# A change to a kernel

A Trainium2 kernel in raw Bass. Each change is traced through the code before it is run; then its result is given, and at the end why.

## The inputs

From the reference program:

~~~python
D_MODEL = 1024
BATCH = 1
SEQ = 512
DEPTH = 1
DEC_BATCH = 8
DEC_SEQ = 1
PAST_LEN = 1024
PAGE_SIZE = 128
MIX_WIDTH = D_MODEL
H_M = 4
MIX_M = MIX_WIDTH // 2
DH_M = MIX_M // H_M
H_A = 4
MIX_A = MIX_WIDTH - MIX_M
DH_A = MIX_A // H_A
H_IDX = 4
D_IDX = 64
TOPK_MAX = 256
N_MEM = 256
H_C = 4
DH_C = D_MODEL // H_C
D_FF = ((8 * D_MODEL // 3 + 127) // 128) * 128
CONV_W = 3
CHUNK = 128
Q_BLOCK = 128
ROPE_THETA = 10000.0
EPS = 1e-6
N_IN = 4 * MIX_M + 2 * H_M + 3 * MIX_A + H_IDX * D_IDX + D_IDX + H_IDX
kernel_name = 'hymba_mlstm_dsa_memxattn_convffn_step'
~~~

The reference program's inputs, by name, type and shape:

~~~text
x_prompt: float32 [1, 512, 1024]
x_sample: float32 [8, 1, 1024]
mem_prompt: float32 [1, 256, 1024]
cache_k: float32 [1, 80, 128, 4, 128]
cache_v: float32 [1, 80, 128, 4, 128]
cache_idx_k: float32 [1, 80, 128, 64]
cache_mem_k: float32 [1, 8, 256, 4, 256]
cache_mem_v: float32 [1, 8, 256, 4, 256]
state_mlstm_c: float32 [1, 8, 4, 128, 128]
state_mlstm_n: float32 [1, 8, 4, 128]
state_mlstm_m: float32 [1, 8, 4]
state_conv: float32 [1, 8, 2, 5632]
page_table: int32 [8, 8]
norm_mix: float32 [1, 1024]
w_in: float32 [1, 1024, 3916]
b_if: float32 [1, 8]
mlstm_norm: float32 [1, 512]
q_norm: float32 [1, 128]
k_norm: float32 [1, 128]
w_out: float32 [1, 1024, 1024]
norm_cross: float32 [1, 1024]
norm_mem: float32 [1, 1024]
w_cq: float32 [1, 1024, 1024]
w_ck: float32 [1, 1024, 1024]
w_cv: float32 [1, 1024, 1024]
w_co: float32 [1, 1024, 1024]
cq_norm: float32 [1, 256]
ck_norm: float32 [1, 256]
norm_ffn: float32 [1, 1024]
w_up: float32 [1, 1024, 5632]
conv_w: float32 [1, 3, 5632]
conv_b: float32 [1, 5632]
w_down: float32 [1, 2816, 1024]
~~~

## The kernel

This version passes the check below. Parts that the changes do not touch are left out, as marked.

~~~python
import numpy as np
from contextlib import ExitStack
import concourse.bass as bass
from concourse import mybir
F32 = mybir.dt.float32
F32R = mybir.dt.float32r
I32 = mybir.dt.int32
U32 = mybir.dt.uint32
ALU = mybir.AluOpType
ACT = mybir.ActivationFunctionType
AX = mybir.AxisListType.X
P = 128
D = 1024
KT = D // P
SEQ = 512
NTT = SEQ // P
B = 8
T = SEQ + B
HALF = T // 2
H = 4
# ... lines 21 to 24 left out
DFF = 2816
NFT = DFF // P
# ... lines 27 to 31 left out
NMEM = 256
# ... lines 33 to 48 left out
    for half in (DH // 2, D_IDX // 2):
        inv = (np.float32(10000.0) ** (-np.arange(half, dtype=np.float32) / np.float32(half))).astype(np.float32)
        ang = pos[:, None] * inv[None, :]
        out.append(np.stack([np.cos(ang), np.sin(ang)], axis=1).astype(np.float32))
    return out
def build(nc, A, O, last_stage=99):
    with ExitStack() as ctx:
        sems = {}
        def sem(name):
            sems[name] = ctx.enter_context(nc.semaphore(name))
            return sems[name]
# ... lines 60 to 71 left out
        ident = sb("ident", [P, P])
# ... lines 73 to 76 left out
        rowsel = sb("rowsel", [B, B, P])
# ... lines 78 to 83 left out
        gains = sb("gains", [P, 82])
        cwrows = sb("cwrows", [2 * NFT, 3, P])
        cw = sb("cw", [P, 3, 2 * NFT])
# ... lines 87 to 95 left out
        G_MIX, G_CROSS, G_MEM, G_FFN, G_CQ, G_ML, G_CB = 0, 8, 16, 24, 32, 34, 38
        R0 = cursor[0]
        def reg(name, shape, at, dt=F32):
            return nc.alloc_sbuf_tensor_at(name, shape, dt, offset=R0 + 4 * at)
# ... lines 100 to 141 left out
        PS = ctx.enter_context(nc.psum_tensor("PS", [P, 8, 512], F32))
        PJ = [PS[:, 0:2, :], PS[:, 2:4, :]]
        TA, TB, XA, XB = (PS[:, b, :] for b in (4, 5, 6, 7))
        consts_in, x_in_s = sem("consts_in"), sem("x_in_s")
        consts_made, vec_ready = sem("consts_made"), sem("vec_ready")
        raw_full = [sem("raw_full0"), sem("raw_full1")]
        hi_full = [sem("hi_full0"), sem("hi_full1")]
        split_full = [sem("split_full0"), sem("split_full1")]
        w_used = [sem("w_used0"), sem("w_used1")]
        out_free = [sem("out_free0"), sem("out_free1")]
        xT_turned, xT_ready, sq_ready, sq_used = sem("xT_turned"), sem("xT_ready"), sem("sq_ready"), sem("sq_used")
        rstd_ready, hs_ready, nhi_ready, nlo_ready = (
            sem("rstd_ready"), sem("hs_ready"), sem("nhi_ready"), sem("nlo_ready"))
        v_step, a_step = sem("v_step"), sem("a_step")
        bank_full = [sem(f"bank{b}_full") for b in range(4)]
        bank_read = [sem(f"bank{b}_read") for b in range(4)]
        BANKS = [TA, TB, XA, XB]
        filled, taken = [0] * 4, [0] * 4
        def pe_bank(pe, b):
            if filled[b]:
                pe.wait_ge(bank_read[b], filled[b])
            filled[b] += 1
            return BANKS[b]
        def rd_bank(eng, b):
            taken[b] += 1
            eng.wait_ge(bank_full[b], taken[b])
            return BANKS[b]
        count = {}
        def signal(eng, ins, s):
            count[s.name] = count.get(s.name, 0) + 1
            ins.then_inc(s, 1)
            eng.wait_ge(s, count[s.name])
        def S(ins, s=None):
# ... lines 175 to 180 stand in the diff
        BASE0 = (N_IN + 1) // 2
        def pe_product(s, out, m, kt, hi, lo, first=True, last=True, k0=0, ks=None):
            for k in ks or range(kt):
                for j, (w, x) in enumerate(((whi, hi), (whi, lo), (wlo, hi))):
                    for half in range(2):
                        ins = nc.tensor.matmul(out[0:m, half, 0:HALF], w[:, s, k, 0:m],
                                               x[:, k0 + k, half * HALF:(half + 1) * HALF],
                                               start=(first and k == 0 and j == 0),
                                               stop=(last and k == kt - 1 and j == 2))
            return ins
        def pe_sumsq(pe, stage, k, squares, width):
            pe.wait_ge(sq_ready, KT * stage + k + 1)
            w = width // 2
            for half in range(2):
                bank = pe_bank(pe, half) if k == 0 else BANKS[half]
                ins = nc.tensor.matmul(bank[:, 0:w], ones[:], squares[:, k % 2, half * w:(half + 1) * w],
                                       start=(k == 0), stop=(k == KT - 1))
            ins.then_inc(sq_used, 1)
        def act_rstd(act, stage, out, width, n):
            act.wait_ge(sq_used, KT * (stage + 1))
            w = width // 2
            for half in range(2):
                S(nc.scalar.activation(out[:, half * w:(half + 1) * w], BANKS[half][:, 0:w], ACT.Ln, bias=epsc[:],
                                       scale=1.0 / n), bank_read[half])
            S(nc.scalar.activation(out[:, 0:width], out[:, 0:width], ACT.Exp, scale=-0.5), rstd_ready)
        def vec_norm(dve, stage, src, r, g0, h, width, lo=None):
            hi, lo = (ahi, alo) if lo is None else lo
            dve.wait_ge(rstd_ready, stage + 1)
            for k in range(KT + 1):
# ... lines 210 to 214 left out
                if k:
                    dve.wait_ge(nhi_ready, KT * stage + k)
                    nc.vector.tensor_tensor(lo[:, k - 1, 0:width], h[:, (k - 1) % 2, 0:width],
                                            hi[:, k - 1, 0:width].bitcast(F32), ALU.subtract).then_inc(nlo_ready, 1)
# ... lines 219 to 252 left out
        def tile_ready(eng, name):
            s, u = uses(TI[name])
            eng.wait_ge(out_free[s], u + 1)
        (misc_tok, gate_abs, gate_ln, iqT_ready, m_rot_ready, iwm_ready, rl_used, rl_ready, sg_full, ikc_full, s_scr_ready,
         s_sum_ready, srow_ready, halves_ready, rows_found, rt_ready, rs_ready, head_sq, head_ss, head_rstd,
         back_ready, sv_stored, stores, pidx_ready) = (sem(x) for x in (
# ... lines 259 to 261 left out
        rt_stored = [sem("rt_stored0"), sem("rt_stored1")]
        heads_turned = sem("heads_turned")
# ... lines 264 to 321 left out
        def pe_turn(pe, name):
# ... lines 323 to 330 left out
            if name[:2] != "mv":
                i = 0 if name[:2] == "mk" else 1
                nc.tensor.transpose(pe_bank(pe, i)[0:B, 0:P], z[:, SEQ:T], ident[:]).then_inc(bank_full[i], 1)
# ... lines 334 to 347 left out
        def act_misc(act):
# ... lines 349 to 352 left out
            act.sem_inc(misc_tok, 1)
# ... lines 354 to 357 left out
        def act_idx_back(act):
            for f in range(3):
                bank = rd_bank(act, f % 2)
                S(nc.scalar.copy(iqT[:, f, :], bank[:]), bank_read[f % 2])
                act.sem_inc(iqT_ready, 1)
# ... lines 363 to 489 left out
        def vec_idx_rounds(dve, n):
            qt, done = idx_now
# ... lines 492 to 679 left out
        SEL = [None, (0, 2), (2, 5), (5, 9)]
# ... lines 681 to 683 left out
        def pe_att(pe, i):
# ... lines 685 to 691 left out
            if i < N_ATT:
                h, qt = divmod(i, NTT)
# ... lines 694 to 697 left out
            if i >= 2:
                j = i - 2
                h, qt = divmod(j, NTT)
# ... lines 701 to 706 left out
        def act_att(act, i):
# ... lines 708 to 715 left out
            if i < N_ATT:
                n = (i % NTT + 1) * P
                act.wait_ge(att_max, i + 1)
                S(nc.scalar.activation(aw[:, i % 2, 0:n], aw[:, i % 2, 0:n], ACT.Exp, bias=acol(i, 1), scale=SCALE,
                                       accum_out=acol(i, 2)), att_exp)
# ... lines 721 to 724 left out
        def vec_att(dve, i):
# ... lines 726 to 732 left out
            if i < N_ATT:
                qt = i % NTT
# ... lines 735 to 738 left out
                bias = negm[:] if qt == 0 else selb[:, SEL[qt][0]:SEL[qt][1], :].rearrange("p a b -> p (a b)")
# ... lines 740 to 742 left out
        HB = H * B
# ... lines 744 to 746 left out
        sp = aw[0:HB, 0, 0:2 * P + 1]
# ... lines 748 to 928 left out
        def act_ml(act, h):
# ... lines 930 to 936 left out
            for st in range(NTT):
# ... lines 938 to 940 left out
                bias = ab[:, 0, st, h:h + 1]
# ... lines 942 to 1004 left out
        def sync_mls(sp):
            for b in range(B):
# ... lines 1007 to 1012 left out
                sp.dma_start(cb[:, b % 2], A["state_mlstm_c"][0, b].rearrange("h e d -> e h d")).then_inc(cs_slot[b % 2], 16)
        c_stored, sc_stored = ([sem(f"{n}{i}") for i in range(2)] for n in ("c_stored", "sc_stored"))
        cs_slot = [sem("cs_slot0"), sem("cs_slot1")]
        def act_mls_load(act):
            act.wait_ge(ym_ready, H)
            act.dma_start(sn[:, 0], A["state_mlstm_n"][0]).then_inc(cs_in, 16)
            act.dma_start(sm[:], A["state_mlstm_m"][0]).then_inc(cs_in, 16)
# ... lines 1020 to 1096 left out
        def act_split_y(act):
            act.wait_ge(ya_ready, 1)
            act.wait_ge(w_used[0], BASE0)
# ... lines 1100 to 1135 left out
        def vec_mixers(dve):
# ... lines 1137 to 1149 left out
            dve.sem_inc(ya_ready, 1)
            vec_split_y(dve)
        FREE = 15600
        gHi = reg("gHi", [P, NFT, T], 0, F32R)
        gLo = reg("gLo", [P, NFT, T], FREE, F32R)
        xT = reg("xT", [P, KT, T], 11440)
        qT = reg("qT", [P, KT, T], 0)
        oT = reg("oT", [P, KT, T], 4160)
        px = reg("px", [P, 2, NMEM], 9344)
        pT = reg("pT", [P, 2, SEQ], 9856)
        x_re = [reg(f"x_re{i}", [P, D], o) for i, o in enumerate((8320, 9344, 10368, 24928))]
        xs_re = reg("xs_re", [B, D], 32624)
        mem_in = reg("mem_in", [P, 2, D], 13440)
        mem_sq = reg("mem_sq", [P, 2, D], FREE)
        memT = reg("memT", [P, KT, NMEM], FREE + 2048)
# ... lines 1165 to 1176 stand in the diff
        mkT = reg("mkT", [P, KT, NMEM], 27888)
        hs2 = reg("hs2", [P, 2, T], 29936)
        rstd2 = reg("rstd2", [P, T], 30976)
        sq2 = reg("sq2", [P, 2, T], 31496)
        kvT = reg("kvT", [P, 2, NMEM], 10880)
# ... lines 1182 to 1192 stand in the diff
        ys_tok = reg("ys_tok", [B, D], 31136)
# ... lines 1194 to 1207 stand in the diff
        for stage, n in PAIRS:
            BASE[stage] = at
            at = (at[0] + n, at[1] + n)
        N_PAIRS = sum(n for _, n in PAIRS)
        def sp_stream(sp, stage, start=0):
            w = A["w_" + stage][0].rearrange("(k p) c -> p k c", p=P)
            base = BASE[stage]
            with sp.Fori(start + 1, dict(PAIRS)[stage] + 1) as i:
                for s in range(2):
                    sp.wait_ge(split_full[s], i + (base[s] - 1))
                    col = i * P + ((1 - s) * DFF - P) if stage == "up" else i * (2 * P) + (s * P - 2 * P)
                    sp.dma_start(raw[:, s], w[:, :, bass.ds(col, P)]).then_inc(raw_full[s], 16)
        def act_split(act, s, u):
            act.wait_ge(raw_full[s], (u + 1) * 16)
            act.wait_ge(w_used[s], u)
            nc.scalar.copy(whi[:, s], raw[:, s]).then_inc(hi_full[s], 1)
        def act_proj(act, stage, evac=None):
            base = BASE[stage]
# ... lines 1226 to 1232 left out
        def pool_split(pool, i):
            for s in range(2):
                pool.wait_ge(hi_full[s], i + (BASE["out"][s] + 1))
                nc.gpsimd.tensor_tensor(wlo[:, s], raw[:, s], whi[:, s].bitcast(F32), ALU.subtract).then_inc(split_full[s], 1)
        def pe_mem_proj(pe, stage):
            base, v = BASE[stage], (0, 4)[stage == "cv"]
            with pe.Fori(0, dict(PAIRS)[stage]) as i:
                for s in range(2):
                    pe.wait_ge(split_full[s], i + (base[s] + 1))
                    pe.wait_ge(out_free[s], i + base[s])
# ... lines 1243 to 1246 left out
                    m.then_inc(w_used[s], 1)
                for s in range(2):
                    pe.wait_ge(kvT_ready, i * 2 + (2 * v + s + 1))
                    for mt in range(2):
                        m = nc.tensor.transpose(PJ[s][:, 1, mt * P:(mt + 1) * P], kvT[:, s, mt * P:(mt + 1) * P], ident[:])
                    m.then_inc(kv_turned, 1)
        def act_mem_proj(act, stage, dst):
            base, v = BASE[stage], (0, 4)[stage == "cv"]
            with act.Fori(0, dict(PAIRS)[stage]) as i:
                for s in range(2):
                    act.wait_ge(w_used[s], i + (base[s] + 1))
                    act.wait_ge(kv_turned, i * 2 + 2 * v)
                    nc.scalar.copy(kvT[:, s], PJ[s][:, 0, 0:NMEM]).then_inc(kvT_ready, 1)
                    act_split(act, s, i + (base[s] + 1))
                for s in range(2):
                    act.wait_ge(kv_turned, i * 2 + (2 * v + s + 1))
                    nc.scalar.copy(dst[:, :, bass.ds(i * (2 * P) + s * P, P)],
                                   PJ[s][:, 1, 0:NMEM].rearrange("p (t f) -> p t f", t=2)).then_inc(out_free[s], 1)
        def pe_pair(pe, stage, i, between=None):
            base = BASE[stage]
            for s in range(2):
                pe.wait_ge(split_full[s], i + (base[s] + 1))
                pe.wait_ge(out_free[s], i + base[s])
                pe_product(s, PJ[s], P, KT, ahi, alo).then_inc(w_used[s], 1)
# ... lines 1271 to 1275 left out
        def vec_residual(dve, stage):
            base = BASE[stage]
            with dve.Fori(0, dict(PAIRS)[stage]) as i:
                for s in range(2):
                    dve.wait_ge(w_used[s], i + (base[s] + 1))
                    x = xT[:, bass.ds(i * 2 + s, 1), :].rearrange("p o (a b) -> p (o a) b", a=2)
                    nc.vector.tensor_tensor(x, x, PJ[s][:, :, 0:HALF], ALU.add).then_inc(out_free[s], 1)
        def stage_done(eng, stage, sems_):
            for s in range(2):
                eng.wait_ge(sems_[s], BASE[stage][s] + dict(PAIRS)[stage])
# ... lines 1286 to 1311 left out
        def vec_turn_in(dve):
            v = nc.vector
            dve.wait_ge(mix_stored, 1)
            for k in range(KT):
                V(v.tensor_copy(memT[:, k], rd_bank(dve, 2 + k % 2)[:, 0:NMEM]), bank_read[2 + k % 2])
                dve.sem_inc(memT_ready, 1)
# ... lines 1318 to 1320 left out
        def vec_mem_keys(dve):
# ... lines 1322 to 1330 left out
            for f in range(KT):
                V(v.tensor_scalar(mkT[:, f], rd_bank(dve, 2 + f % 2)[:, 0:NMEM], gains[:, G_CQ + f % 2:G_CQ + f % 2 + 1], None,
                                  ALU.mult), bank_read[2 + f % 2])
                dve.sem_inc(kn_ready, 1)
# ... lines 1335 to 1338 left out
        def pe_mem_keys(pe):
            pe.wait_ge(mk_ready, 1)
# ... lines 1341 to 1345 left out
        def act_query(act):
            def evac(i, s):
                nc.scalar.copy(qT[:, bass.ds(i * 2 + s, 1), :].rearrange("p o (a b) -> p (o a) b", a=2), PJ[s][:, :, 0:HALF])
                act.wait_ge(qsq_used, i)
                nc.scalar.activation(sq2[:, s].rearrange("p (a b) -> p a b", a=2), PJ[s][:, :, 0:HALF],
                                     ACT.Square).then_inc(out_free[s], 1)
# ... lines 1352 to 1358 left out
            act.sem_inc(rq_ready, 1)
        def pe_query(pe):
            bank = pe_bank(pe, 0)
            def sums(i):
                for s in range(2):
                    pe.wait_ge(out_free[s], i + BASE["cq"][s])
# ... lines 1365 to 1371 left out
            pe_proj(pe, "cq", 1, sums)
            sums(H)
            pe.wait_ge(qsq_used, H)
            pe.sem_inc(bank_full[0], 1)
        def vec_query(dve):
            dve.wait_ge(rq_ready, 1)
            V(nc.vector.tensor_scalar(rq[:, 0:NTT], rq[:, 0:NTT], SCALE_C, None, ALU.mult))
            V(nc.vector.tensor_scalar(rq[0:B, NTT], rq[0:B, NTT], SCALE_C, None, ALU.mult))
# ... lines 1380 to 1386 stand in the diff
                pe.wait_ge(kn_ready, KT)
            bank = pe_bank(pe, score_bank(i))
            for dh in range(2):
                m = nc.tensor.matmul(bank[:, 0:NMEM], qT[:, 2 * h + dh, qt * P:(qt + 1) * P], mkT[:, 2 * h + dh, :],
                                     start=(dh == 0), stop=(dh == 1))
            m.then_inc(bank_full[score_bank(i)], 1)
        def pe_cross(pe, i):
            if 0 <= i - 1 < N_ATT:
# ... lines 1395 to 1400 left out
            if i >= 2 and (i - 2) % NTT == NTT - 1:
                h = (i - 2) // NTT
                pe.wait_ge(xa_turned, i - 1)
# ... lines 1404 to 1411 left out
        def act_cross(act, i):
            if i >= 2 and (i - 2) % NTT == NTT - 1:
                h = (i - 2) // NTT
                act.wait_ge(xa_done, h + 1)
                S(nc.scalar.copy(oT[:, 2 * h:2 * h + 2, 0:SEQ], PJ[h % 2]), xa_read)
            if 0 <= i - 1 < N_ATT:
                j = i - 1
                qt = j % NTT
                bank = rd_bank(act, 0)
# ... lines 1421 to 1428 stand in the diff
                j = i - 1
                dve.wait_ge(xa_exp, j + 1)
                V(v.reciprocal(xcol(j, 3), xcol(j, 2)))
                V(v.tensor_scalar(px[:, j % 2], px[:, j % 2], xcol(j, 3), None, ALU.mult), xa_p)
# ... lines 1433 to 1452 stand in the diff
                              gains[:, G_CQ:G_CQ + 2].unsqueeze(1).unsqueeze(3).to_broadcast([P, H, 2, B]), ALU.mult), qs_ready)
            dve.wait_ge(qst_ready, 1)
            q = qs_tok[:].rearrange("b (h d) -> b h d", h=H)
            V(v.tensor_tensor(q, q, rq[0:B, NTT].unsqueeze(2).to_broadcast([B, H, 2 * DH]), ALU.mult), qsn_ready)
        def pe_sample_q(pe):
            pe.wait_ge(qs_ready, 1)
            for i in range(2):
                bank = pe_bank(pe, i)
                for k in range(4):
                    m = nc.tensor.transpose(bank[0:B, k * P:(k + 1) * P], qs[:, 4 * i + k, :], ident[:])
                m.then_inc(bank_full[i], 1)
            pe.wait_ge(qsn_ready, 1)
        def act_sample_q(act):
            for i in range(2):
# ... lines 1467 to 1501 stand in the diff
            V(v.reciprocal(xc[0:HB, 11:12], xc[0:HB, 10:11]))
            V(v.tensor_scalar(xp[:], xp[:], xc[0:HB, 11:12], None, ALU.mult), xs_p)
# ... lines 1504 to 1546 stand in the diff
            act.wait_ge(o_ready, 1)
            for k in range(KT):
                S(nc.scalar.copy(ahi[:, k], oT[:, k]), y_hi)
        def vec_split_o(dve):
            for k in range(KT):
                dve.wait_ge(y_hi, KT + k + 1)
                V(nc.vector.tensor_tensor(alo[:, k], oT[:, k], ahi[:, k].bitcast(F32), ALU.subtract), y_lo)
        def pe_hist(pe):
            pe.wait_ge(hist_in, 16)
            for i in range(2):
                bank = pe_bank(pe, 2 + i)
                for f in range(NFT):
# ... lines 1559 to 1654 stand in the diff
                for f in range(4):
                    m = nc.tensor.transpose(bank[0:2 + B, f * P:(f + 1) * P], ulast[:, 4 * i + f, :], ident[:])
                m.then_inc(bank_full[i % 2], 1)
        def act_last(act):
            stage_done(act, "up", w_used)
            for i in range(2 * NFT // 4):
                S(nc.scalar.copy(conv_rows[:, i * SEQ:(i + 1) * SEQ], rd_bank(act, i % 2)[0:2 + B, :]), bank_read[i % 2])
# ... lines 1662 to 1664 left out
        def sp_down(sp):
            w = A["w_down"][0].rearrange("(k p) c -> p k c", p=P)
            base = BASE["down"]
            with sp.Fori(0, KT // 2) as i:
                for j in range(6):
                    s, (k0, kn) = j % 2, THIRDS[j % 3]
                    sp.wait_ge(split_full[s], i * 3 + (base[s] + j // 2))
                    sp.dma_start(raw[:, s, 0:kn], w[:, k0:k0 + kn, bass.ds(i * (2 * P) + (j // 3) * P, P)]).then_inc(raw_full[s], 16)
        def act_down(act, start, end):
            base = BASE["down"]
            with act.Fori(start, end) as i:
                for s in range(2):
                    act_split(act, s, i + (base[s] + 1))
        def pe_down_pair(pe, i):
            base = BASE["down"]
            for j in range(6):
# ... lines 1681 to 1687 stand in the diff
        def vec_down(dve):
            base = BASE["down"]
            with dve.Fori(0, KT // 2) as i:
                for o in range(2):
                    dve.wait_ge(w_used[o], i * 3 + (base[o] + 2 + o))
                    x = xT[:, bass.ds(i * 2 + o, 1), :].rearrange("p a (c b) -> p (a c) b", c=2)
                    nc.vector.tensor_tensor(x, x, PJ[o][:, :, 0:HALF], ALU.add).then_inc(out_free[o], 1)
        def pe_out(pe):
            for o in range(2):
                pe.wait_ge(out_free[o], BASE["down"][o] + KT // 2)
            for k in range(KT):
                bank = pe_bank(pe, k % 2)
                for tt in range(NTT):
                    m = nc.tensor.transpose(bank[:, tt * P:(tt + 1) * P], xT[:, k, tt * P:(tt + 1) * P], ident[:])
                m.then_inc(bank_full[k % 2], 1)
            for i in range(2):
                bank = pe_bank(pe, 2 + i)
                for k in range(4):
                    m = nc.tensor.transpose(bank[0:B, k * P:(k + 1) * P], xT[:, 4 * i + k, SEQ:T], ident[:])
# ... lines 1707 to 1713 stand in the diff
                if k % 4 == 3:
                    act.dma_start(O["y_prompt"][0].rearrange("(t p) d -> p t d", p=P)[:, :, (k - 3) * P:(k + 1) * P],
                                  y_tok[:, :, (k - 3) * P:(k + 1) * P]).then_inc(stores, 16)
            act.wait_ge(y_ready, 1)
            act.dma_start(O["y_sample"][:, 0], ys_tok[:]).then_inc(stores, 16)
        def vec_out(dve):
            for i in range(2):
                V(nc.vector.tensor_copy(ys_tok[:, i * SEQ:(i + 1) * SEQ], rd_bank(dve, 2 + i)[0:B, :]), bank_read[2 + i])
            dve.sem_inc(y_ready, 1)
        def sync_reload(sp):
            sp.wait_ge(ym_ready, H)
            sp.wait_ge(spT_ready, 1)
            sp.dma_start(mem_in[:], A["mem_prompt"][0].rearrange("(t p) d -> p t d", p=P)).then_inc(x_in_s, 16)
            for t in range(NTT):
                sp.dma_start(x_re[t][:], A["x_prompt"][0, t * P:(t + 1) * P, :]).then_inc(x_in_s, 16)
            sp.dma_start(xs_re[:], A["x_sample"][:, 0, :]).then_inc(x_in_s, 16)
        def sync_tail(sp):
            w = A["w_out"][0].rearrange("(k p) c -> p k c", p=P)
            for s in range(2):
                sp.wait_ge(split_full[s], BASE["out"][s])
# ... lines 1734 to 1738 left out
            for s in range(2):
                sp.wait_ge(split_full[s], BASE["co"][s])
                sp.dma_start(raw[:, s], A["w_co"][0].rearrange("(k p) c -> p k c", p=P)[:, :, s * P:(s + 1) * P]).then_inc(
                    raw_full[s], 16)
            sp_cache(sp)
            sp.wait_ge(xs_used, B)
            sp.wait_ge(mem_stored, 32)
            sp.dma_start(hist_rows[:], A["state_conv"][0].rearrange("b j c -> (b j) c")).then_inc(hist_in, 16)
            sp.dma_start(O["s_conv"][0, :, 0], A["state_conv"][0, :, 1]).then_inc(stores, 16)
            sp_stream(sp, "co", 1)
            sp_stream(sp, "up")
            sp_down(sp)
# ... lines 1751 to 1757 stand in the diff
                act_split(act, s, BASE["out"][s])
            act_mixers(act)
            act.wait_ge(stores, 16 * 8)
            act.wait_ge(sv_stored, 16)
            for i in range(2):
                act.wait_ge(rt_stored[i], 32)
                act.wait_ge(c_stored[i], 16 * (H // 2))
                act.wait_ge(sc_stored[i], 16 * (B // 2))
            act.sem_inc(mix_stored, 1)
            for k in range(KT):
                act.wait_ge(memT_ready, k + 1)
                act.wait_ge(sq_used, KT + max(k - 1, 0))
                nc.scalar.activation(sq2[:, k % 2, 0:NMEM], memT[:, k], ACT.Square).then_inc(sq_ready, 1)
            act_rstd(act, 1, rstd2, NMEM, D)
            for k in range(KT):
                act.wait_ge(hs_ready, KT + k + 1)
                nc.scalar.copy(hmhi[:, k], hs2[:, k % 2, 0:NMEM]).then_inc(nhi_ready, 1)
            act_proj(act, "out")
            stage_done(act, "out", out_free)
            act_norm(act, 2, xT, T, ahi)
# ... lines 1778 to 1790 stand in the diff
            act_sample_v(act)
            act_split_o(act)
            act_proj(act, "co")
            stage_done(act, "co", out_free)
            act_norm(act, 3, xT, T, ahi)
            act.wait_ge(h_zero, 1)
            act_up(act)
# ... lines 1798 to 1801 left out
            act.wait_ge(mem_stored, 32)
# ... lines 1803 to 1869 left out
        def _(sp):
            for t in range(NTT):
                sp.dma_start(x_in[:, t, :], A["x_prompt"][0, t * P:(t + 1) * P, :]).then_inc(x_in_s, 16)
            sp.dma_start(xs_in[:], A["x_sample"][:, 0, :]).then_inc(x_in_s, 16)
            w_in = A["w_in"][0].rearrange("(k p) c -> p k c", p=P)
            for n, (name, col) in enumerate(IN_TILES):
# ... lines 1876 to 1878 left out
                if name == "ikw":
# ... lines 1880 to 1883 left out
                    sp.sem_inc(raw_full[s], 16)
                else:
                    sp.dma_start(raw[:, s], w_in[:, :, col:col + P]).then_inc(raw_full[s], 16)
            sync_tail(sp)
        @block.gpsimd
        def _(pool):
            g = nc.gpsimd
            made = [0]
            def made_by(ins):
                made[0] += 1
                ins.then_inc(consts_made, 1)
# ... lines 1895 to 1910 left out
            for n in range(N_IN):
# ... lines 1912 to 1914 left out
                g.tensor_tensor(wlo[:, s, :, 0:w], raw[:, s, :, 0:w], whi[:, s, :, 0:w].bitcast(F32),
                                ALU.subtract).then_inc(split_full[s], 1)
# ... lines 1917 to 1919 left out
        def _(act):
# ... lines 1921 to 1942 left out
            def split_hi(n):
# ... lines 1944 to 1946 left out
                if u:
                    act.wait_ge(w_used[s], u)
# ... lines 1949 to 1952 left out
            for k in range(KT):
                act.wait_ge(xT_turned, k + 1)
                a.copy(xT0[:, k, 0:SEQ], PJ[k % 2][:, 0, :])
                a.copy(xT0[:, k, SEQ:T], PJ[k % 2][:, 1, 0:B]).then_inc(xT_ready, 1)
# ... lines 1957 to 1996 left out
        def _(pe):
# ... lines 1998 to 2016 left out
            for n in range(N_IN):
# ... lines 2018 to 2022 left out
                for q in range(4):
                    ins = pe_product(s, PJ[s], m, KT, ahi, alo, ks=range(2 * q, 2 * q + 2))
# ... lines 2025 to 2034 left out
def kernel(**inputs):
# ... lines 2036 to 2038 left out
    arrays, A, O = {}, {}, {}
    rope_main, rope_index = rope_tables()
    for name, value in list(inputs.items()) + [("rope_main", rope_main), ("rope_index", rope_index)]:
        value = np.ascontiguousarray(value)
        arrays[f"in_{name}"] = value
        A[name] = nc.dram_tensor(f"in_{name}", value.shape, mybir.dt.from_np(value.dtype), kind="ExternalInput").ap()
    for name, shape in zip(_OUT_NAMES, _OUT_SHAPES):
        O[name] = nc.dram_tensor(f"out_{name}", shape, F32, kind="ExternalOutput").ap()
# ... lines 2047 to 2049 left out
~~~

## The check

Each version is built for the chip and then run in the instruction-level simulator with its race detector on. The run must end, and the outputs must be finite and agree with the reference within bounds. A version can fail by a data race, a semaphore race, a deadlock, NaN or inf, wrong values, a read of memory that it has not written, or a refusal by the build. The simulator fills memory that was never written with NaN and refuses most reads of bytes that still belong to an earlier tile. The race detector takes semaphore waits and drains, with what follows from them, as order. Queue order serves between TensorE's matmuls and transposes, except in the row-tile case below; on another engine it does not order a compute instruction's write after an earlier compute instruction's read, whatever the distance. It also counts as data races, when nothing orders them, two engines on one PSUM bank and 32-partition quadrant, reads included; two matmuls from different row tiles of one tiling mode into one bank and quadrant; and two Pool instructions in which different Q7 cores both read or both write the same 16 partitions, the cores being counted from each operand's start partition. A wait on an engine's compute instruction covers its earlier compute instructions. Most reads of SBUF or PSUM bytes last written under another tensor's name are refused, padding included.

## Change 1, to the kernel above

~~~diff
--- before.py
+++ after.py
@@ -175,6 +175,9 @@
             signal(nc.scalar, ins, a_step if s is None else s)
         def V(ins, s=None):
             signal(nc.vector, ins, v_step if s is None else s)
+        def other_reads(b):
+            name = bank_read[b].name
+            count[name] = count.get(name, 0) + 1
         def uses(n):
             return n % 2, n // 2
         N_IN = len(IN_TILES)
@@ -1165,12 +1168,13 @@
         hmhi = reg("hmhi", [P, KT, NMEM], FREE + 4096, F32R)
         hmlo = reg("hmlo", [P, KT, NMEM], FREE + 6144, F32R)
         ckv = [reg(f"ckv{i}", [P, 2, D], o) for i, o in enumerate((FREE, FREE + 2048, FREE + 4096, 32576))]
-        prod = reg("prod", [P, 2, D], 23792)
+        qb = reg("qb", [P, 2, D], 29936)
         qs_tok = reg("qs_tok", [B, D], FREE + 6144)
         xS = reg("xS", [P, 2, H, B], FREE + 7168)
         xSm = reg("xSm", [P, B, 2, HB], 8320)
-        xO = reg("xO", [HB, 2, SEQ], FREE + 6144)
+        xO = reg("xO", [P, SEQ], FREE + 6144)
         xp = reg("xp", [HB, NMEM], FREE + 7232)
+        o_half = reg("o_half", [P, 2 * P], 9344)
         qs = reg("qs", [P, KT, B], FREE + 7488)
         mk_t = reg("mk_t", [P, 2, D], 23792)
         mv_t = reg("mv_t", [P, 2, D], 25840)
@@ -1182,11 +1186,9 @@
         rq = reg("rq", [P, 5, H], 32536)
         xc = reg("xc", [P, 16], 32560)
         hist_rows = reg("hist_rows", [2 * B, 2 * DFF], FREE)
-        ub = reg("ub", [P, 2, 2, 2 + T], 27040)
-        gl = reg("gl", [P, 2, SEQ], 29128)
-        hconv = reg("hconv", [P, 2 * NFT, B], 33848)
-        cS = reg("cS", [P, 2, NFT, B], 34200)
-        gS = reg("gS", [P, NFT, B], 34552)
+        ub = reg("ub", [P, 2, 2 + T], 27040)
+        cc = reg("cc", [P, 2, T], 28088)
+        gl = reg("gl", [P, T], 29128)
         hist = reg("hist", [P, 2 * NFT, B, 2], 32704)
         ulast = reg("ulast", [P, 2 * NFT, 2 + B], 33408)
         y_tok = reg("y_tok", [P, NTT, D], 27040)
@@ -1194,14 +1196,12 @@
         conv_rows = nc.alloc_sbuf_tensor_at("conv_rows", [2 + B, 2 * DFF], F32, offset=ahi_at)
         (mix_stored, memT_ready, ck_ss, ck_rstd, mk_ready, kn_ready, qsq_used, rq_ready,
          xa_max, xa_exp, xa_p, xa_turned, xa_done, xa_read, qs_ready, qst_ready, qsn_ready, xs_max, xs_exp, xs_p, xsT_ready,
-         xs_scored, xs_used, xo_ready, o_ready, hist_in, u_free, gelu_done, g_lo,
-         kvT_ready, kv_turned, y_ready, mem_stored, h_zero,
-         c_made, prod_ready, hi_made, sc_made, sg_made, gs_lo) = (sem(x) for x in (
+         xs_scored, xs_used, xo_ready, o_ready, hist_in, u_free, c_ready, gelu_done, g_lo,
+         kvT_ready, kv_turned, qb_full, qb_read, kq_ready, up_step, y_ready, mem_stored, h_zero) = (sem(x) for x in (
              "mix_stored memT_ready ck_ss ck_rstd mk_ready kn_ready qsq_used rq_ready "
              "xa_max xa_exp xa_p xa_turned xa_done xa_read qs_ready qst_ready qsn_ready xs_max xs_exp xs_p xsT_ready "
-             "xs_scored xs_used xo_ready o_ready hist_in u_free gelu_done g_lo "
-             "kvT_ready kv_turned y_ready mem_stored h_zero "
-             "c_made prod_ready hi_made sc_made sg_made gs_lo").split())
+             "xs_scored xs_used xo_ready o_ready hist_in u_free c_ready gelu_done g_lo "
+             "kvT_ready kv_turned qb_full qb_read kq_ready up_step y_ready mem_stored h_zero").split())
         ckv_full = [sem(f"ckv_full{i}") for i in range(4)]
         PAIRS = [("out", 4), ("ck", 4), ("cv", 4), ("cq", 4), ("co", 4), ("up", NFT), ("down", 12)]
         BASE, at = {}, (BASE0, N_IN - BASE0)
@@ -1380,7 +1380,7 @@
         def xcol(j, c):
             return xc[:, 4 * (j % 2) + c:4 * (j % 2) + c + 1]
         def score_bank(i):
-            return 2 + i % 2 if i < B + 2 else 2
+            return 2 + i % 2
         def pe_cross_score(pe, i):
             h, qt = divmod(i, NTT)
             if i == 0:
@@ -1421,8 +1421,13 @@
                 S(nc.scalar.copy(pT[:, :, qt * P:(qt + 1) * P], bank[:, 0:NMEM].rearrange("p (t q) -> p t q", t=2)), bank_read[0])
                 act.sem_inc(xa_turned, 1)
             if i < N_ATT:
+                h, qt = divmod(i, NTT)
                 act.wait_ge(xa_max, i + 1)
-                S(nc.scalar.activation(px[:, i % 2], px[:, i % 2], ACT.Exp, bias=xcol(i, 1), accum_out=xcol(i, 2)), xa_exp)
+                if i >= 2:
+                    act.wait_ge(xa_turned, i - 1)
+                S(nc.scalar.activation(px[:, i % 2], BANKS[score_bank(i)][:, 0:NMEM], ACT.Exp, bias=xcol(i, 1),
+                                       scale=rq[:, qt, h:h + 1], accum_out=xcol(i, 2)), xa_exp)
+                act.sem_inc(bank_read[score_bank(i)], 1)
         def vec_cross(dve, i):
             v = nc.vector
             if 0 <= i - 1 < N_ATT:
@@ -1433,20 +1438,22 @@
             if i < N_ATT:
                 h, qt = divmod(i, NTT)
                 bank = rd_bank(dve, score_bank(i))
-                if i >= 2:
-                    dve.wait_ge(xa_turned, i - 1)
-                V(v.tensor_scalar(px[:, i % 2], bank[:, 0:NMEM], rq[:, qt, h:h + 1], None, ALU.mult), bank_read[score_bank(i)])
-                V(v.tensor_reduce(xcol(i, 0), px[:, i % 2], AX, ALU.max))
-                V(v.tensor_scalar(xcol(i, 1), xcol(i, 0), -1.0, None, ALU.mult), xa_max)
+                other_reads(score_bank(i))
+                V(v.tensor_reduce(xcol(i, 0), bank[:, 0:NMEM], AX, ALU.max))
+                V(v.tensor_scalar(xcol(i, 1), xcol(i, 0), rq[:, qt, h:h + 1], -1.0, ALU.mult, ALU.mult), xa_max)
+        def load_cache(eng, n):
+            name = "cache_mem_k" if n < B else "cache_mem_v"
+            eng.dma_start(ckv[n % 4][:], A[name][0, n % B].rearrange("(t p) h d -> p t (h d)", p=P)).then_inc(
+                ckv_full[n % 4], 16)
+        def act_cache(act):
+            stage_done(act, "cv", w_used)
+            act.wait_ge(mk_ready, 1)
+            for n in range(4):
+                load_cache(act, n)
         def sp_cache(sp):
-            stage_done(sp, "cv", w_used)
-            sp.wait_ge(mk_ready, 1)
-            for n in range(2 * B):
-                if n >= 4:
-                    sp.wait_ge(*((xs_scored, n - 3) if n - 4 < B else (xs_used, n - 4 - B + 1)))
-                name = "cache_mem_k" if n < B else "cache_mem_v"
-                sp.dma_start(ckv[n % 4][:], A[name][0, n % B].rearrange("(t p) h d -> p t (h d)", p=P)).then_inc(
-                    ckv_full[n % 4], 16)
+            for n in range(4, 2 * B):
+                sp.wait_ge(*((xs_scored, n - 3) if n - 4 < B else (xs_used, n - 4 - B + 1)))
+                load_cache(sp, n)
         def vec_sample_q(dve):
             v = nc.vector
             V(v.tensor_tensor(qs[:].rearrange("p (h a) b -> p h a b", a=2), qT[:, :, SEQ:T].rearrange("p (h a) b -> p h a b", a=2),
@@ -1467,35 +1474,43 @@
                 S(nc.scalar.copy(qs_tok[:, i * SEQ:(i + 1) * SEQ], rd_bank(act, i)[0:B, :]), bank_read[i])
             act.sem_inc(qst_ready, 1)
         def pe_sample_k(pe, b):
-            for i in (1 - b % 2, b % 2):
-                nc.tensor.matmul(pe_bank(pe, 2 + i)[:], rowsel[:, b, :], qs_tok[:, i * SEQ:(i + 1) * SEQ], start=True,
-                                 stop=True).then_inc(bank_full[2 + i], 1)
+            if b >= 1:
+                pe.wait_ge(qb_read, b)
+            for i in range(2):
+                m = nc.tensor.matmul(PJ[1][:, i, :], rowsel[:, b, :], qs_tok[:, i * SEQ:(i + 1) * SEQ], start=True, stop=True)
+            m.then_inc(qb_full, 1)
+        def act_sample_k(act, b):
+            act.wait_ge(qb_full, b + 1)
+            if b >= 2:
+                act.wait_ge(kq_ready, b - 1)
+            S(nc.scalar.copy(qb[:, b % 2].rearrange("p (a c) -> p a c", a=2), PJ[1]), qb_read)
+        def pool_sample_k(pool):
+            for b in range(B):
+                pool.wait_ge(ckv_full[b % 4], 16 * (b // 4 + 1))
+                pool.wait_ge(qb_read, b + 1)
+                k = ckv[b % 4]
+                nc.gpsimd.tensor_tensor(k[:], k[:], qb[:, b % 2].unsqueeze(1).to_broadcast([P, 2, D]),
+                                        ALU.mult).then_inc(kq_ready, 1)
         def vec_sample_k(dve, b):
             v = nc.vector
-            if b == 0:
-                dve.wait_ge(mem_stored, 32)
-            dve.wait_ge(ckv_full[b % 4], 16 * (b // 4 + 1))
-            for i in (1 - b % 2, b % 2):
-                V(v.tensor_tensor(prod[:, :, i * SEQ:(i + 1) * SEQ], ckv[b % 4][:, :, i * SEQ:(i + 1) * SEQ],
-                                  rd_bank(dve, 2 + i).unsqueeze(1).to_broadcast([P, 2, SEQ]), ALU.mult), bank_read[2 + i])
-            dve.sem_inc(xs_scored, 1)
-            V(v.tensor_reduce(xS[:, :, :, b], prod[:].rearrange("p t (h d) -> p t h d", h=H), AX, ALU.add),
-              qs_ready if b == B - 1 else None)
+            dve.wait_ge(kq_ready, b + 1)
+            V(v.tensor_reduce(xS[:, :, :, b], ckv[b % 4][:].rearrange("p t (h d) -> p t h d", h=H), AX, ALU.add), xs_scored)
         def pe_sample_soft(pe):
-            pe.wait_ge(qs_ready, 2)
-            bank = pe_bank(pe, 2)
+            pe.wait_ge(xs_scored, B)
+            bank = pe_bank(pe, 1)
             for t in range(2):
                 m = nc.tensor.transpose(bank[0:HB, t * P:(t + 1) * P], xS[:, t].rearrange("p h b -> p (h b)"), ident[:])
-            m.then_inc(bank_full[2], 1)
+            m.then_inc(bank_full[1], 1)
         def pe_sample_turn(pe):
             pe.wait_ge(xs_p, 1)
-            bank = pe_bank(pe, 3)
+            bank = pe_bank(pe, 1)
             for t in range(2):
                 m = nc.tensor.transpose(bank[:, t * HB:(t + 1) * HB], xp[:, t * P:(t + 1) * P], ident[0:HB, 0:HB])
-            m.then_inc(bank_full[3], 1)
+            m.then_inc(bank_full[1], 1)
         def vec_sample_soft(dve):
             v = nc.vector
-            V(v.tensor_copy(xp[:], rd_bank(dve, 2)[0:HB, 0:NMEM]), bank_read[2])
+            V(v.tensor_copy(xp[:], rd_bank(dve, 1)[0:HB, 0:NMEM]))
+            dve.sem_inc(bank_read[1], 1)
             V(v.tensor_reduce(xc[0:HB, 8:9], xp[:], AX, ALU.max))
             V(v.tensor_scalar(xc[0:HB, 9:10], xc[0:HB, 8:9], -1.0, None, ALU.mult), xs_max)
             dve.wait_ge(xs_exp, 1)
@@ -1504,43 +1519,45 @@
         def vec_sample_turn(dve):
             v = nc.vector
             V(v.memset(xSm[:], 0.0))
-            w = rd_bank(dve, 3)[:, 0:2 * HB].rearrange("p (t h b) -> p t h b", t=2, h=H)
+            w = rd_bank(dve, 1)[:, 0:2 * HB].rearrange("p (t h b) -> p t h b", t=2, h=H)
             for b in range(B):
-                V(v.tensor_copy(xSm[:, b].rearrange("p t (h b) -> p t h b", h=H)[:, :, :, b], w[:, :, :, b]),
-                  bank_read[3] if b == B - 1 else None)
+                V(v.tensor_copy(xSm[:, b].rearrange("p t (h b) -> p t h b", h=H)[:, :, :, b], w[:, :, :, b]))
+            dve.sem_inc(bank_read[1], 1)
             dve.sem_inc(xsT_ready, 1)
         def act_sample_soft(act):
             act.wait_ge(xs_max, 1)
+            other_reads(1)
+            other_reads(1)
             S(nc.scalar.activation(xp[:], xp[:], ACT.Exp, bias=xc[0:HB, 9:10], accum_out=xc[0:HB, 10:11]), xs_exp)
         def pe_sample_v(pe, b):
             if b == 0:
                 pe.wait_ge(xsT_ready, 1)
                 pe_bank(pe, 1)
-                pe_bank(pe, 3)
             pe.wait_ge(ckv_full[b % 4], 16 * (B // 4 + b // 4 + 1))
-            for half, bank in enumerate((TB, XB)):
+            for half in range(2):
                 for t in range(2):
-                    m = nc.tensor.matmul(bank[0:HB, :], xSm[:, b, t, :], ckv[b % 4][:, t, half * SEQ:(half + 1) * SEQ],
-                                         start=(b == 0 and t == 0), stop=(b == B - 1 and t == 1))
+                    r = HB * (2 * half + t)
+                    m = nc.tensor.matmul(TB[r:r + HB, :], xSm[:, b, t, :], ckv[b % 4][:, t, half * SEQ:(half + 1) * SEQ],
+                                         start=(b == 0), stop=(b == B - 1))
             m.then_inc(xs_used, 1)
         def act_sample_v(act):
             act.wait_ge(xs_used, B)
-            S(nc.scalar.copy(xO[:, 0], TB[0:HB, :]), bank_read[1])
+            S(nc.scalar.copy(xO[:], TB[:, :]), bank_read[1])
             act.sem_inc(xo_ready, 1)
         def pe_sample_out(pe):
-            pe.wait_ge(xo_ready, 2)
+            pe.wait_ge(xo_ready, 1)
             bank = pe_bank(pe, 2)
-            for f in range(KT):
-                m = nc.tensor.transpose(bank[:, f * HB:(f + 1) * HB], xO[:, f // 4, (f % 4) * P:(f % 4 + 1) * P],
-                                        ident[0:HB, 0:HB])
+            for c in range(4):
+                m = nc.tensor.transpose(bank[:, c * P:(c + 1) * P], xO[:, c * P:(c + 1) * P], ident[:])
             m.then_inc(bank_full[2], 1)
         def vec_sample_out(dve):
-            dve.wait_ge(xs_used, B)
-            V(nc.vector.tensor_copy(xO[:, 1], XB[0:HB, :]), bank_read[3])
-            dve.sem_inc(xo_ready, 1)
-            o = rd_bank(dve, 2)[:, 0:KT * HB].rearrange("p (f r) -> p f r", f=KT)
+            o = rd_bank(dve, 2)[:, 0:4 * P].rearrange("p (c a t r) -> p c a t r", c=4, a=2, t=2)
+            part = o_half[:].rearrange("p (c a r) -> p c a r", c=4, a=2)
+            V(nc.vector.tensor_copy(part, o[:, :, :, 0, :]))
             for h in range(H):
-                V(nc.vector.tensor_copy(oT[:, 2 * h:2 * h + 2, SEQ:T], o[:, 2 * h:2 * h + 2, h * B:(h + 1) * B]),
+                c = 2 * (h % 2)
+                V(nc.vector.tensor_tensor(oT[:, 2 * h:2 * h + 2, SEQ:T], part[:, c:c + 2, h // 2, h * B:(h + 1) * B],
+                                          o[:, c:c + 2, h // 2, 1, h * B:(h + 1) * B], ALU.add),
                   bank_read[2] if h == H - 1 else None)
             dve.sem_inc(o_ready, 1)
         def act_split_o(act):
@@ -1559,96 +1576,59 @@
                     m = nc.tensor.transpose(bank[:, f * 2 * B:(f + 1) * 2 * B],
                                             hist_rows[:, (i * NFT + f) * P:(i * NFT + f + 1) * P], ident[0:2 * B, 0:2 * B])
                 m.then_inc(bank_full[2 + i], 1)
-        def taps(j):
-            return cw[:, j].unsqueeze(2).to_broadcast([P, 2 * NFT, B])
         def vec_hist(dve):
-            v = nc.vector
             for i in range(2):
-                V(v.tensor_copy(hist[:, i * NFT:(i + 1) * NFT].rearrange("p f b j -> p (f b j)"),
-                                rd_bank(dve, 2 + i)[:, 0:NFT * 2 * B]), bank_read[2 + i])
-            V(v.tensor_tensor(hconv[:], hist[:, :, :, 1], taps(1), ALU.mult))
-            V(v.tensor_tensor(hist[:, :, :, 0], hist[:, :, :, 0], taps(0), ALU.mult))
-            V(v.tensor_tensor(hconv[:], hconv[:], hist[:, :, :, 0], ALU.add))
-            V(v.tensor_tensor(hconv[:], hconv[:], gains[:, G_CB:G_CB + 2 * NFT].unsqueeze(2).to_broadcast([P, 2 * NFT, B]),
-                              ALU.add))
+                V(nc.vector.tensor_copy(hist[:, i * NFT:(i + 1) * NFT].rearrange("p f b j -> p (f b j)"),
+                                        rd_bank(dve, 2 + i)[:, 0:NFT * 2 * B]), bank_read[2 + i])
             stage_done(dve, "co", w_used)
-            V(v.memset(ub[:, :, :, 0:2], 0.0), h_zero)
-        UP_SPLIT = 16
-        def c_bank(s, r):
-            return BANKS[2 * r + s]
+            V(nc.vector.memset(ub[:, :, 0:2], 0.0), h_zero)
+        UP_STEPS = 13
         def act_up(act):
             base = BASE["up"]
-            a = nc.scalar
-            a.preload_act_table_set("gelu_apprx_tanh_and_others")
-            def high(i):
-                act.wait_ge(prod_ready, i + 1)
-                a.copy(gHi[:, i, 0:SEQ], c_bank(1, i % 2)[:]).then_inc(hi_made, 1)
-            def sample_gelu(k, i0, i1):
-                act.wait_ge(sc_made, k + 1)
-                a.activation(gS[:, i0:i1], cS[:, 1, i0:i1], ACT.Gelu_apprx_tanh).then_inc(sg_made, 1)
-            for i in range(NFT):
-                r = i % 2
+            nc.scalar.preload_act_table_set("gelu_apprx_tanh_and_others")
+            with act.Fori(0, NFT) as i:
+                for s in range(2):
+                    act_split(act, s, i + (base[s] + 1))
+                    act.wait_ge(u_free, i * 2 + s)
+                    nc.scalar.copy(ub[:, s, 2:2 + T].rearrange("p (a b) -> p a b", a=2), PJ[s][:, :, 0:HALF])
+                    act.wait_ge(*((gelu_done, i) if s == 0 else (g_lo, i)))
+                    f = i + (1 - s) * NFT
+                    nc.scalar.activation(cc[:, s].rearrange("p (a b) -> p a b", a=2), PJ[s][:, :, 0:HALF], ACT.Identity,
+                                         bias=gains[:, bass.ds(f + G_CB, 1)], scale=cw[:, 2, bass.ds(f, 1)]).then_inc(
+                        out_free[s], 1)
+                    if s == 0:
+                        act.wait_ge(c_ready, i * 2 + 1)
+                        act.wait_ge(g_lo, i)
+                        nc.scalar.activation(gl[:], cc[:, 0], ACT.Gelu_apprx_tanh).then_inc(gelu_done, 1)
+        def vec_up(dve):
+            v = nc.vector
+            base = BASE["up"]
+            with dve.Fori(0, NFT) as i:
+                n = [0]
+                def step(*instructions):
+                    for ins in instructions:
+                        ins.then_inc(up_step, 1)
+                    n[0] += len(instructions)
+                    dve.wait_ge(up_step, i * UP_STEPS + n[0])
                 for s in range(2):
                     f = i + (1 - s) * NFT
-                    act_split(act, s, base[s] + i + 1)
-                    if i >= 2:
-                        act.wait_ge(u_free, 2 * (i - 2) + s + 1)
-                    a.copy(ub[:, s, r, 2:2 + T].rearrange("p (a b) -> p a b", a=2), PJ[s][:, :, 0:HALF]).then_inc(out_free[s], 1)
-                    if i >= 2:
-                        act.wait_ge(g_lo, i - 1)
-                    act.wait_ge(out_free[s], base[s] + i + 1)
-                    a.copy(ulast[:, f, :], ub[:, s, r, SEQ:2 + T])
-                    a.activation(c_bank(s, r)[:], ub[:, s, r, 2:2 + SEQ], ACT.Identity, bias=gains[:, G_CB + f:G_CB + f + 1],
-                                 scale=cw[:, 2, f:f + 1]).then_inc(c_made, 1)
-                    if s == 0 and i >= 1:
-                        high(i - 1)
-                act.wait_ge(u_free, 2 * i + 1)
-                if i >= 2:
-                    act.wait_ge(prod_ready, i - 1)
-                a.activation(gl[:, r], c_bank(0, r)[:], ACT.Gelu_apprx_tanh).then_inc(gelu_done, 1)
-                if i == UP_SPLIT:
-                    sample_gelu(0, 0, UP_SPLIT)
-            high(NFT - 1)
-            sample_gelu(1, UP_SPLIT, NFT)
-        def vec_up(dve):
-            v = nc.vector
-            def conv(i, s):
-                r = i % 2
-                f = i + (1 - s) * NFT
-                c = c_bank(s, r)[:]
-                dve.wait_ge(c_made, 2 * i + s + 1)
-                V(v.scalar_tensor_tensor(c, ub[:, s, r, 1:1 + SEQ], cw[:, 1, f:f + 1], c, ALU.mult, ALU.add))
-                V(v.scalar_tensor_tensor(c, ub[:, s, r, 0:SEQ], cw[:, 0, f:f + 1], c, ALU.mult, ALU.add), u_free)
-            def low(i):
-                dve.wait_ge(hi_made, i + 1)
-                v.tensor_tensor(gLo[:, i, 0:SEQ], c_bank(1, i % 2)[:], gHi[:, i, 0:SEQ].bitcast(F32),
-                                ALU.subtract).then_inc(g_lo, 1)
-            def sample_conv(i0, i1):
-                dve.wait_ge(c_made, 2 * i1)
-                c = cS[:, :, i0:i1]
-                V(v.tensor_tensor(c, ulast[:].rearrange("p (h f) c -> p h f c", h=2)[:, :, i0:i1, 2:2 + B],
-                                  taps(2).rearrange("p (h f) b -> p h f b", h=2)[:, :, i0:i1], ALU.mult))
-                V(v.tensor_tensor(c, c, hconv[:].rearrange("p (h f) b -> p h f b", h=2)[:, :, i0:i1], ALU.add), sc_made)
-            def sample_out(k, i0, i1):
-                dve.wait_ge(sg_made, k + 1)
-                g = gS[:, i0:i1]
-                V(v.tensor_tensor(g, g, cS[:, 0, i0:i1], ALU.mult))
-                V(v.tensor_copy(gHi[:, i0:i1, SEQ:T], g))
-                V(v.tensor_tensor(gLo[:, i0:i1, SEQ:T], g, gHi[:, i0:i1, SEQ:T].bitcast(F32), ALU.subtract), gs_lo)
-            for i in range(NFT):
-                conv(i, 0)
-                if i >= 1:
-                    low(i - 1)
-                conv(i, 1)
+                    c = cc[:, s]
+                    hj = [hist[:, bass.ds(f, 1), :, j].rearrange("p o b -> p (o b)") for j in range(2)]
+                    col = [cw[:, j, bass.ds(f, 1)] for j in range(2)]
+                    dve.wait_ge(out_free[s], i + (base[s] + 1))
+                    step(*(v.scalar_tensor_tensor(y, x, col[1], y, ALU.mult, ALU.add)
+                           for y, x in ((c[:, 0:SEQ], ub[:, s, 1:1 + SEQ]), (c[:, SEQ:T], hj[1]))))
+                    step(*[v.scalar_tensor_tensor(y, x, col[0], y, ALU.mult, ALU.add)
+                           for y, x in ((c[:, 0:SEQ], ub[:, s, 0:SEQ]), (c[:, SEQ:T], hj[0]))],
+                         v.tensor_copy(ulast[:, bass.ds(f, 1), :], ub[:, s, SEQ:2 + T].unsqueeze(1)))
+                    dve.sem_inc(u_free, 1)
+                    dve.sem_inc(c_ready, 1)
                 dve.wait_ge(gelu_done, i + 1)
-                V(v.tensor_tensor(c_bank(1, i % 2)[:], c_bank(1, i % 2)[:], gl[:, i % 2], ALU.mult), prod_ready)
-                if i == UP_SPLIT - 1:
-                    sample_conv(0, UP_SPLIT)
-                elif i == UP_SPLIT:
-                    sample_out(0, 0, UP_SPLIT)
-            sample_conv(UP_SPLIT, NFT)
-            low(NFT - 1)
-            sample_out(1, UP_SPLIT, NFT)
+                step(v.tensor_tensor(gl[:], gl[:], cc[:, 1], ALU.mult))
+                step(v.tensor_copy(gHi[:, bass.ds(i, 1), :], gl[:].unsqueeze(1)))
+                step(v.tensor_tensor(gLo[:, bass.ds(i, 1), :], gl[:].unsqueeze(1), gHi[:, bass.ds(i, 1), :].bitcast(F32),
+                                     ALU.subtract))
+                dve.sem_inc(g_lo, 1)
         def pe_last(pe):
             for i in range(2 * NFT // 4):
                 bank = pe_bank(pe, i % 2)
@@ -1681,7 +1661,6 @@
                 s, (k0, kn), o = j % 2, THIRDS[j % 3], j // 3
                 pe.wait_ge(split_full[s], i * 3 + (base[s] + j // 2 + 1))
                 pe.wait_ge(g_lo, k0 + kn)
-                pe.wait_ge(gs_lo, 1 if k0 + kn <= UP_SPLIT else 2)
                 if j % 3 == 0:
                     pe.wait_ge(out_free[o], i + base[o])
                 pe_product(s, PJ[o], P, kn, gHi, gLo, first=(j % 3 == 0), last=(j % 3 == 2), k0=k0).then_inc(w_used[s], 1)
@@ -1707,7 +1686,6 @@
                 m.then_inc(bank_full[2 + i], 1)
         def act_out(act):
             act.wait_ge(g_lo, NFT)
-            act.wait_ge(gs_lo, 2)
             for k in range(KT):
                 S(nc.scalar.copy(y_tok[:, :, k * P:(k + 1) * P], rd_bank(act, k % 2)[:].rearrange("p (t f) -> p t f", t=NTT)),
                   bank_read[k % 2])
@@ -1751,7 +1729,10 @@
         def pool_tail(pool):
             pool_split(pool, 0)
             pool_satt(pool)
-            with pool.Fori(1, N_PAIRS) as i:
+            with pool.Fori(1, 17) as i:
+                pool_split(pool, i)
+            pool_sample_k(pool)
+            with pool.Fori(17, N_PAIRS) as i:
                 pool_split(pool, i)
         def act_tail(act):
             for s in range(2):
@@ -1778,13 +1759,15 @@
             act_mem_proj(act, "ck", mk_t)
             act_mem_proj(act, "cv", mv_t)
             act_mem_keys(act)
-            act.wait_ge(mk_ready, 1)
+            act_cache(act)
             stage_done(act, "cv", out_free)
             for name, t in (("p_mem_k", mk_t), ("p_mem_v", mv_t)):
                 act.dma_start(O[name][0, 0].rearrange("(t p) h d -> p t (h d)", p=P), t[:]).then_inc(mem_stored, 16)
             act_query(act)
             act_sample_q(act)
             for i in range(N_ATT + 2):
+                if i < B:
+                    act_sample_k(act, i)
                 act_cross(act, i)
                 if i == B:
                     act_sample_soft(act)
~~~

### Trace

1. The hunks in order.
 - `other_reads(b)`: bumps `count` for `bank_read[b]` at build time.
 - Buffers: `prod` gives way to `qb` [P,2,D] at 29936; `xO` becomes [P,SEQ]; `o_half` at 9344; `ub`, `cc`, `gl` are resized; `hconv`, `cS`, `gS` go.
 - Semaphores: `c_ready`, `qb_full`, `qb_read`, `kq_ready`, `up_step` come in, six others go.
 - `score_bank` always alternates banks 2 and 3.
 - `act_cross`/`vec_cross`: Exp reads the score bank directly, with `scale=rq`.
 - Cache loads: the first four on the ACT queue, the rest on SP.
 - `pe/act/pool/vec_sample_k`: the query row goes through PJ[1] and `qb`; Pool multiplies into `ckv`.
 - `*_sample_soft`, `*_sample_turn`: PSUM bank 1 in place of 2 and 3.
 - `pe_sample_v`, `*_sample_out`: four 32-row blocks in TB.
 - `vec_hist`, `act_up`, `vec_up`: a dynamic loop with SBUF `cc`.
 - `pe_down_pair` and `act_out` drop `gs_lo`; `pool_tail` is split at 17; `act_tail` calls `act_cache` and `act_sample_k`.

2. Cross scores. Does ACT read a bank that DVE still reads? `tensor_reduce` carries V, then the second V signals `xa_max`; ACT does `act.wait_ge(xa_max, i + 1)` first. The bias is max·rq·(-1), the scale is rq, and rq is a positive rstd times `SCALE_C`, so exp(rq·s − rq·max) is right. At i=2, px slot 0 is rewritten after `act.wait_ge(xa_turned, 1)`, which follows the transposes of j=0. PE refills the bank after `act.sem_inc(bank_read[...])`, which follows S's completion wait. DVE's `other_reads` adds one per i, so the later `bank_read[2]` wait in `vec_sample_out` includes ACT's increments. This closes.

3. PJ[1] for the query broadcast. The first write follows `sums(H)`, which waits for the last `out_free[1]`. For b=1, PE waits `qb_read` ≥ 1. The next other user is `pe_cross` at i=9 (h=1, PJ[1]), behind `pe.wait_ge(xa_turned, 8)`; ACT gives the eighth `xa_turned` in trip 8, after `act_sample_k(7)` in trip 7 has waited for its copy. No bank conflict here.

4. `qb` and `ckv`. `qb` covers 29936..31984, over the old `hs2`, `rstd2` and part of `sq2`, and ACT writes it under its own name first. Slot reuse at b=2 waits `kq_ready` ≥ 1, which is Pool's b=0. Pool multiplies `ckv` in place after `ckv_full`, DVE reduces after `kq_ready`, and SP reloads n=4 after `xs_scored` ≥ 1. `ckv[3]` starts at 32576, where `xc` ends (32560+16). Pool operands are SBUF only. This closes.

5. Pool order. Pairs before `co` number 4+4+4+4=16, so `Fori(1, 17)` takes 1..16, the last being `co`'s first pair. Its `raw` load stands before `sp_cache(sp)` in `sync_tail`. Pool does not need a later weight before `pool_sample_k`, and the loop from 17 follows. No cycle there.

6. `pe_sample_v` and the output. r = 32·(2·half+t) gives 0, 32, 64, 96, four distinct quadrants. `start=(b == 0)` clears only the written quadrant of the bank, as the Trainium skill's PSUM page gives the zero region, so the four groups do not clear each other. K is 128 throughout, so there is one row tile. The transpose gives columns c·128+64a+32t+r. Head h has f=2h, so a=h//2 and c=2(h%2): matches `part[:, c:c+2, h // 2, ...]`. The add has one PSUM input. `o_half` lies on old `px` bytes, written after PE's later `bank_full[2]`, so the earlier transposes are done.

7. Bank 1 accounting. What do the build-time counters give?
 - `rd_bank` does `taken[b] += 1` and `eng.wait_ge(bank_full[b], taken[b])`.
 - `taken` is one Python list for all engines, advanced in the order in which engine bodies are built, not in run order.
 - In the printed lines before the change, ACT calls `rd_bank` on banks 0 and 1 (`act_idx_back`, `act_sample_q`, `act_last`, `act_out`), and DVE on 2 and 3. With one reader per bank the shared list is harmless.
 - Now `vec_sample_soft` and `vec_sample_turn` call `rd_bank(dve, 1)`.

8. Does `other_reads(1)`, called twice in `act_sample_soft`, repair that? It raises `count[bank_read[1].name]`, used only by `signal`. That makes the `act_sample_v` wait on `bank_read[1]` right: the two `dve.sem_inc(bank_read[1], 1)` are included. It does not touch `taken[1]`. The `bank_full` side has no correction in the diff.

9. Numbers. Let N be the fills of bank 1 signalled up to and including `pe_sample_q`'s. The ACT body appears before the tensor body; the vector header is in an omitted stretch. With ACT built first, all its reads are counted: N, then `act_last` with odd i of 0..10 (five), then `act_out` with odd k of 0..7 (four), so `taken[1]` = N+9. `vec_sample_soft` then gets `wait_ge(bank_full[1], N+10)`.

10. What does `bank_full[1]` reach? `pe_sample_soft` raises it to N+1. PE next needs `pe.wait_ge(xs_p, 1)` in `pe_sample_turn`, and `xs_p` comes from DVE's last line of `vec_sample_soft`, behind the wait for N+10. ACT waits `xs_max` in `act_sample_soft`, also from DVE after that point. `pe_last` and `pe_out`, which would raise the semaphore further, come later on PE. DVE, PE and ACT therefore wait on each other for ever.

11. Could the other build order save it? With DVE built first, its waits would be for 1 and 2, already met long before, and DVE would read TB without waiting for the transposes: a data race. ACT would wait too high afterwards. Neither order works. Engine bodies are built whole, each with its own tail call, so the two streams cannot interleave. Placing vector after ACT is the likely layout: the omitted stretch between the ACT and tensor bodies has room for it.

12. The up stage, briefly. In `vec_up`, steps per trip: 2+3 for each s gives 10, plus 3 is 13 = `UP_STEPS`. `ub` reuse by `u_free` ≥ 2i+s fits, and `cc` slot 0 waits `gelu_done` ≥ i, with the gate product already using `gl`. But for s=0 the next `cc` write needs only GELU's read, which is ACT's. No earlier failure arises, since this stage comes after the samples.

13. Weighing. Steps 2 to 6 order their new accesses. Step 10 is met at the sample softmax on every schedule, given the printed counter and ACT built before vector; the race of step 11 would need the opposite layout. The forecast is a hang in `vec_sample_soft` at its wait on `bank_full[1]`.

Verdict before the run: it deadlocks (chance of passing: 9 in 100).

### Result

The version deadlocked.

~~~text
DeadlockException: Deadlock detected!
simulate(): machine quiescent with 9 timeline(s) still parked — deadlock:
  Core 0: PE waits for DVE, DVE waits for PE.
  The program has branches, so an instruction said to be still to come may never run.
  Core 0: PE is stuck at I-8388 (EventSemaphore, just before kernel.py:1508): xs_p (Sem228) is 0 and must be >= 1. DVE I-4575 (TensorScalarPtr, kernel.py:1518) would add 1, but comes 6 instructions after I-4565, where DVE is stuck.
  Core 0: DVE is stuck at I-4565 (TensorCopy, kernel.py:1512): bank1_full (Sem125) is 47 and must be >= 56. PE I-8390 (Matmult, kernel.py:1508) would add 1, but comes 2 instructions after I-8388, where PE is stuck; 9 more instructions would add to it.
  Core 0: SP is stuck at I-414 (DMACopy, kernel.py:1446): xs_used (Sem231) is 0 and must be >= 1. PE I-8409 (Matmult, kernel.py:1540) would add 1, but comes 16 instructions after I-8388, where PE is stuck; 7 more instructions would add to it.
  Core 0: PL is stuck at I-806 (TensorTensor, kernel.py:1236): hi_full0 (Sem106) is 33 and must be >= 34. ACT I-2471 (TensorCopy, kernel.py:1223) would add 1, but comes 59 instructions after I-2359, where ACT is stuck; 3 more instructions would add to it.
  Core 0: ACT is stuck at I-2359 (Activation, kernel.py:1531): xs_max (Sem226) is 0 and must be >= 1. DVE I-4570 (TensorSc
~~~

## Trying a fix

Steps 7 to 10 found this fault. DVE waits for `bank1_full` 56 while PE has raised it to 47, so N is 46 and 56 is N+10; PE waits for `xs_p`. The DVE reads need numbers 47 and 48, reserved where ACT is built, which also raises the too low waits of `act_last` and `act_out` by two.

~~~diff
--- before.py
+++ after.py
@@ -1510,5 +1510,6 @@
         def vec_sample_soft(dve):
             v = nc.vector
-            V(v.tensor_copy(xp[:], rd_bank(dve, 1)[0:HB, 0:NMEM]))
+            dve.wait_ge(bank_full[1], soft_fills[0])
+            V(v.tensor_copy(xp[:], TB[0:HB, 0:NMEM]))
             dve.sem_inc(bank_read[1], 1)
             V(v.tensor_reduce(xc[0:HB, 8:9], xp[:], AX, ALU.max))
@@ -1520,13 +1521,17 @@
             v = nc.vector
             V(v.memset(xSm[:], 0.0))
-            w = rd_bank(dve, 1)[:, 0:2 * HB].rearrange("p (t h b) -> p t h b", t=2, h=H)
+            dve.wait_ge(bank_full[1], soft_fills[1])
+            w = TB[:, 0:2 * HB].rearrange("p (t h b) -> p t h b", t=2, h=H)
             for b in range(B):
                 V(v.tensor_copy(xSm[:, b].rearrange("p t (h b) -> p t h b", h=H)[:, :, :, b], w[:, :, :, b]))
             dve.sem_inc(bank_read[1], 1)
             dve.sem_inc(xsT_ready, 1)
+        soft_fills = []
         def act_sample_soft(act):
             act.wait_ge(xs_max, 1)
-            other_reads(1)
-            other_reads(1)
+            for _ in range(2):
+                other_reads(1)
+                taken[1] += 1
+                soft_fills.append(taken[1])
             S(nc.scalar.activation(xp[:], xp[:], ACT.Exp, bias=xc[0:HB, 9:10], accum_out=xc[0:HB, 10:11]), xs_exp)
         def pe_sample_v(pe, b):
~~~

The DVE waits become 47 and 48, the fills of `pe_sample_soft` and `pe_sample_turn`, and ACT's later reads of bank 1 start at 49. The `bank_read` counts already include both DVE reads. The list needs ACT to be built before DVE, which the 56 confirms. The remaining risk is a second fault in the output blocks or the up stage, neither of which the failed run reached; the printed orders there appear sound. Chance of passing: 83 in 100.

The patched version passed the check.

The passing run confirms the turns 47 and 48, and the output and up stages that the first run never reached; the patched version was not run on a chip. It cures the fault: each reader waits for its own fill, and nothing of the change is given up. That `act_last` and `act_out` would have read too early was not tested alone. The list still depends on ACT being built before DVE.

## Why change 1 failed

The deciding rule comes from the code: a `rd_bank` wait is right only if `taken[b]` advances in the order in which PE's fills raise `bank_full[b]`. Build order gives that within one engine's body. Across two bodies it gives it only where all reads of the body built first also come first in the run, and here `act_last` and `act_out` read bank 1 after DVE. Before the change these DVE reads used banks 2 and 3, whose printed `rd_bank` calls are all DVE's. A chip would hang too: the program was built, and its semaphore wait cannot be met.

The trace in hindsight. Steps 7 to 10 decided it, and their N+10 against N+1 is what the message shows.

False is step 11's race, with its "already met long before", which step 13 takes up again; ACT would indeed wait too high, but from its first read. On its own premise ACT's first bank 1 wait would be 3 after one fill, and PE's refill needs `bank_read[1]`, so that order would likely hang early too (not run).

The ACT-first order was a guess from left-out lines. The message settles it, and the repair needs it, since `soft_fills` must be filled before DVE is built.

Not noticed in the trace: `act_last` and `act_out` would wait two fills too low on bank 1. The failing run did not reach that stage, and the patched version lacks the fault. Step 1 also lists `cc` as resized, where the diff adds it as a new buffer.

To carry over. When a change gives a PSUM bank a second reading engine, check every build-time counter behind its waits, here `taken` as well as `count`, and compare the order in which the engine bodies are built, which sets those counters, with the order in which the fills and reads run.
